# One block: mLSTM, attention and convolution mixers with squared-ReLU feed-forward

A Trainium2 kernel in Tile, and a series of changes to it. Each change is traced through the code, then its result is given.

The kernel traces its instructions through its own list scheduler: each task carries an engine, a modelled cost, a `prio` and dependencies, and the trace order follows the modelled clocks. Weights stream from HBM into eight `raw` tiles, and each is split into a rounded `hi` by ScalarE and a remainder `lo` by VectorE, five steps ahead of the matmuls that use them. Matmuls accumulate into PSUM banks of the two tags `mm` and `mx`, four slots each; `room` lets a block take banks only when every reader of the banks it replaces has been issued. Some pairs of 512-column blocks use seven products instead of eight for a K chunk: `p2`, `p3` and `p4` add to the pair's own banks, and `p1`, `p5`, `p6` and `p7` go to four shared banks that ScalarE drains. Each `done` task's `fin`, set when the last product of a bank is written, releases that bank's readers.

## The inputs

The reference program's inputs, by name, type and shape:

~~~text
x: float32 [1, 256, 2048]
norm_mix: float32 [1, 2048]
w_in: float32 [1, 2048, 6676]
b_in: float32 [1, 6676]
mlstm_conv_w: float32 [1, 4, 2048]
mlstm_conv_b: float32 [1, 2048]
mlstm_head_norm: float32 [1, 8, 128]
fox_head_norm: float32 [1, 4, 128]
conv_dw_w: float32 [1, 31, 512]
conv_dw_b: float32 [1, 512]
conv_ln_g: float32 [1, 512]
conv_ln_b: float32 [1, 512]
w_out: float32 [1, 2048, 2048]
norm_ffn: float32 [1, 2048]
w_up: float32 [1, 2048, 8192]
w_down: float32 [1, 8192, 2048]
final_norm: float32 [2048]
~~~

## The kernel

This version passes the check below. Parts that the changes do not touch are left out, as marked.

~~~python
from contextlib import ExitStack
import concourse.bass as bass
from concourse import mybir
from concourse._compat import with_exitstack
F32 = mybir.dt.float32
F32R = mybir.dt.float32r
BF = mybir.dt.bfloat16
AF = mybir.ActivationFunctionType
OP = mybir.AluOpType
AX = mybir.AxisListType
P = 128
S = 256
D = 2048
KC = D // P
HD = 128
NH = 8
NF = 4
FF = 8192
DM = 1024
DA = 512
EPS = 1e-6
RS = HD ** -0.5
C_V, C_O, C_I, C_F = 2048, 3072, 4096, 4104
C_QA, C_KA, C_VA, C_FA = 4112, 4624, 5136, 5648
C_U, C_G = 5652, 6164
NEG = -1.0e30
NG = 2 * NH + NF
@with_exitstack
def trunk(ctx: ExitStack, tc, x, norm_mix, w_in, b_in, mlstm_conv_w, mlstm_conv_b,
# ... lines 30 to 34 left out
    def pool(name, side=None, **kw):
        return tc.tile_pool(name=name, bufs=1, side=side, **kw)
# ... lines 37 to 39 left out
    def sbt(pl, shape, name, dt=F32, bufs=1, tag=None):
        return pl.tile(shape, dt, name=name, tag=tag or name, bufs=bufs)
    def bank(tag, shape=(P, 512)):
        return mm_pool.tile(list(shape), F32, name=tag, tag=tag, bufs=4)
    act, dve, pe, pool_e = nc.scalar, nc.vector, nc.tensor, nc.gpsimd
    def mul(o, l, r, start, stop):
        pe.matmul(o, l, r, start=start, stop=stop, skip_group_check=True)
    clock = dict(act=0.0, dve=0.0, pool=0.0, pe=0.0, ctl=0.0)
    queue = {e: [] for e in clock}
    LAT = 0.15
    TABLE = 1.3
    table = [None]
    class Buf:
        def __init__(self, rot):
            self.rot, self.readers, self.t, self.on = rot, [], None, False
    class Rot:
        def __init__(self, n):
            self.n, self.hist = n, []
    class Task:
        def __init__(self, eng, cost, fn, deps=(), prio=10, table=None, takes=(), uses=(), lag=0.0):
            self.eng, self.cost, self.fn, self.prio, self.table, self.lag = eng, cost, fn, prio, table, lag
            self.deps = [d for d in deps if d is not None]
            self.takes, self.fin = takes, None
            for b in uses:
                b.readers.append(self)
    def done_at(t):
        e = Task("none", 0.0, None)
        e.fin = t
        return e
    def task(*a, **kw):
        t = Task(*a, **kw)
        queue[t.eng].append(t)
        return t
    def t_act(cost, fn, *a, **kw):
        return task("act", cost, fn, *a, **kw)
    def t_dve(cost, fn, *a, **kw):
        return task("dve", cost, fn, *a, **kw)
    def t_pe(cost, fn, *a, **kw):
        return task("pe", cost, fn, *a, **kw)
    def t_pool(cost, fn, *a, **kw):
        return task("pool", cost, fn, *a, **kw)
    def t_ctl(fn, *a, **kw):
        return task("ctl", 0.0, fn, *a, **kw)
    def room(takes):
        r, more = 0.0, {}
        for b in takes:
            h = b.rot.hist
            m = len(h) + more.get(id(h), 0)
            more[id(h)] = more.get(id(h), 0) + 1
            if m >= b.rot.n:
                for u in h[m - b.rot.n].readers:
                    if u.fin is None:
                        return None
                    r = max(r, u.fin + LAT)
        return r
    def ready(t):
        r = 0.0
        for d in t.deps:
            if d.fin is None:
                return None
            r = max(r, d.fin + (0.0 if d.eng == t.eng else LAT))
        q = room(t.takes)
        return None if q is None else max(r + t.lag, q)
    def take(takes):
        for b in takes:
            b.rot.hist.append(b)
    def issue(t, r):
        e = t.eng
        queue[e].remove(t)
        take(t.takes)
        cost = t.cost
        if t.table and t.table != table[0]:
            cost += TABLE
            table[0] = t.table
        t.fn()
        t.fin = max(clock[e], r) + cost
        if e != "ctl":
            clock[e] = t.fin
    def best(e):
        now, pick = clock[e], None
        for i, t in enumerate(queue[e]):
            r = ready(t)
            if r is None:
                continue
            p = t.prio + (1.5 if t.table and t.table != table[0] else 0.0)
            key = (0, p, i, r) if r <= now + 0.02 else (1, r, p, i)
            if pick is None or key < pick[0]:
                pick = (key, t, r, max(r, now))
        return pick
    def run(until, engines=("ctl", "act", "dve", "pool")):
        while True:
            picks = [p for p in (best(e) for e in engines) if p and p[3] < until]
            if not picks:
                return
            p = min(picks, key=lambda q: q[3])
            issue(p[1], p[2])
    def force(ok):
        while not ok():
            picks = [p for p in (best(e) for e in clock) if p]
            assert picks, "no task can be issued"
            p = min(picks, key=lambda q: (q[3], q[1].prio))
            issue(p[1], p[2])
    def extras():
        while True:
            run(clock["pe"])
            p = best("pe")
            if not p or p[2] > clock["pe"] - MARGIN:
                return
            issue(p[1], p[2])
    MARGIN = 0.8
    WARM = 44
    def ca(n, ps=False):
        return 0.11 + 0.00083 * n + (0.05 if ps else 0.0)
    def cd(n):
        return 0.13 + 0.00105 * n
    def cut(c):
        return slice(c * 512, (c + 1) * 512)
    pools = {}
    def open_pool(name, side):
        g = pool(name, side, reuse_waits="tile")
        pools[name] = (g, g.__enter__())
    def close_pool(name):
        pools.pop(name)[0].__exit__(None, None, None)
    def pl(name):
        return pools[name][1]
# ... lines 165 to 168 left out
    def mx_buf():
        return Buf(mx_rot)
    RAWN = 4 * 272
    NRAW = 8
    def raw_tile():
        return sbt(base, [P, RAWN], "raw", bufs=NRAW)
    def v(ap):
        return ap.rearrange("(r p) -> r p", p=P)
    rows = {
        "p1": [("nm", v(norm_mix[0])), ("bqk", v(b_in[0:2 * DM])),
# ... lines 179 to 182 left out
               ("lg", v(conv_ln_g[0])), ("lb", v(conv_ln_b[0]))],
        "p2": [("mcw", mlstm_conv_w[0].rearrange("t (r p) -> (t r) p", p=P))],
        "p3": [("cw", conv_dw_w[0].rearrange("t (r p) -> (t r) p", p=P))],
    }
    rowp, cols, nrow, colt = {}, {}, {}, {}
# ... lines 188 to 195 left out
    def col(nm, i=0):
        name, r = cols[nm]
        return colt[name][:, r + i:r + i + 1]
# ... lines 199 to 227 left out
    def bcast(ap, n):
        return bass.AP(tensor=ap.tensor, offset=ap.offset, ap=[[0, P], [1, n]])
    nst = [0]
    def small(n=2):
        nst[0] += n
        return st[:, nst[0] - n:nst[0]]
    def rsqrt(o, i):
        pool_e.tensor_tensor(o, i, mhalf[:, 0:i.shape[1]], OP.pow)
    units = []
    class Block:
        def __init__(self, kind, w, st, key, tag="mm"):
            self.kind, self.w, self.st, self.key, self.tag = kind, w, st, key, tag
            self.n = 2 if kind == "A" else w // P
            self.bufs = [Buf(mm_rot if tag == "mm" else mx_rot) for _ in range(self.n)]
            self.done = [Task("pe", 0.0, None) for _ in range(self.n)]
            self.started = False
            self.need = {}
    def unit(b, src, c0, k0, last, gates=0, gside=None, seven=None):
        n = 4 if b.w == 512 else 8
        units.append(dict(b=b, src=src, c0=c0, ks=list(range(k0, k0 + n)), w=b.w,
                          g=gates, gside=gside, last=last, first=not b.started, seven=seven))
        b.started = True
    def block_units(b, src, c0, k0=0, nk=KC, **kw):
# ... lines 251 to 256 left out
    NHL = 5
# ... lines 258 to 261 left out
    def arrival(u, h):
        return loaded.setdefault((u, h), Task("none", 0.0, None))
    def load(n, now=0.0):
        if n >= len(sent):
            return
        u, h = sent[n]
# ... lines 268 to 270 left out
        t = raw_tile()
        m = len(d["ks"]) // 2
        w = d["w"] + d["g"]
        off = d["g"] if d["gside"] == "left" else 0
# ... lines 275 to 285 left out
    def free(u, h, users):
        freed.append(t_ctl(lambda: load(place[u, h] + NRAW, max(t.fin for t in users)), users + freed[-1:]))
# ... lines 288 to 291 left out
    SEVEN = (("p3", 0, 1), ("p1", 1, 0), ("p2", 1, 1), ("p5", 1, 0), ("p7", 0, 0), ("p6", 0, 1), ("p4", 1, 1))
# ... lines 293 to 302 left out
    def piece(u, h):
        return raws[u, h][0]
    def sum_task(i):
        s = steps[i]
        e, p = s["e"], s["p"]
        o, l, r = {"p5": ((e, 0), (e - 1, 0), (e, 0)),
                   "p7": ((e - 1, 0), (e - 1, 1), (e - 1, 0)),
                   "p6": ((e - 1, 1), (e - 1, 1), (e, 0)),
                   "p4": ((e, 1), (e, 1), (e - 1, 1))}[p]
        after = [halves[i - {"p5": 2, "p7": 3, "p6": 5, "p4": 4}[p]]] + [sums[k] for k in (i - 1, i - 2) if k in sums]
        sums[i] = t_dve(C_LO, lambda: dve.tensor_sub(piece(*o), piece(*l), piece(*r)),
                        after + [arrival(*l), arrival(*r)], prio=-1)
        return sums[i]
    def split_seven(i, deps):
        s = steps[i]
        u, h = s["u"], s["h"]
        if s["p"] in ("p5", "p7", "p6", "p4"):
            deps = deps + [sum_task(i)]
        def hi():
            hl[i] = [sbt(base, [P, 2, 512], "hi", F32R, bufs=NHL), None]
            act.activation(hl[i][0], piece(u, h), AF.Copy)
        def lo():
            hl[i][1] = sbt(base, [P, 2, 512], "lo", F32R, bufs=NHL)
            dve.tensor_sub(hl[i][1], piece(u, h), hl[i][0].bitcast(F32))
        a = his[i] = t_act(C_HI, hi, deps + [arrival(u, h), his[i - 1]], prio=-1)
        halves[i] = t_dve(C_LO, lo, [a, lo_used.get(i - NHL), halves[i - 1]], prio=-1)
        if s["p"] == "p4":
            e = s["e"]
            free(e, 0, [halves[i - 3], sums[i - 1]])
# ... lines 332 to 336 left out
    C_HI, C_LO = 1.06, 1.22
    def split_tasks(i, deps):
        if i >= len(steps):
            return
        if steps[i]["p"]:
# ... lines 342 to 344 left out
        d = units[u]
        n = len(d["ks"]) // 2
        def hi():
            hl[i] = [sbt(base, [P, n, d["w"]], "hi", F32R, bufs=NHL), None]
            act.activation(hl[i][0], raws[u, h][0], AF.Copy)
        deps = deps + [arrival(u, h)]
        prio = -1 if i >= NHL else (-2.78, -2.62, -2.22, -1.93, -1.64)[i]
        late_ = u >= U_FFN
        a = his[i] = t_act(C_HI if late_ else ca(1024), hi, deps + [his.get(i - 1)], prio=prio)
        last = [a]
        if d["g"]:
# ... lines 356 to 365 left out
        def lo():
            hl[i][1] = sbt(base, [P, n, d["w"]], "lo", F32R, bufs=NHL)
            dve.tensor_sub(hl[i][1], raws[u, h][0], hl[i][0].bitcast(F32))
        b = t_dve(C_LO if late_ else cd(1024), lo, [a, lo_used.get(i - NHL), halves.get(i - 1)], prio=prio)
        halves[i] = b
        free(u, h, [b] + last)
    def seven_matmuls(i):
# ... lines 373 to 376 left out
        ks = units[s["u"]]["ks"]
        plain = {"p1": (0, 0), "p2": (2, 0), "p4": (2, 1)}
        if g["packed"]:
            plain["p7"] = (0, 1)
        ps = {"p2": lambda: o["b"][0].bufs[0].t, "p3": lambda: o["b"][1].bufs[0].t,
              "p4": lambda: o["b"][0].bufs[1].t}.get(p, lambda: o["extra"][p].t)()
        own = p not in ("p2", "p3", "p4")
        start = own and g["first"]
        if p == "p3":
            start, o["b"][1].bufs[0].on = not o["b"][1].bufs[0].on, True
        stop = g["last"] if own else p in g["ends"]
        for ii in range(2):
            if p in plain:
# ... lines 390 to 393 left out
            else:
                m = {"p5": 0, "p6": 1, "p3": 2, "p7": 3}[p]
                if m == 3 and g["fourth"]:
                    xh, xl = (g["fourth"].t[:, v_, ii, :] for v_ in range(2))
                else:
                    xh, xl = (g["sums"]()[:, v_, m, ii, :] for v_ in range(2))
            mul(ps, xh, hi[:, ii, :], start and ii == 0, False)
            mul(ps, xh, lo[:, ii, :], False, False)
            mul(ps, xl, hi[:, ii, :], False, stop and ii == 1)
    def matmuls(i, toks):
        u, half = steps[i]["u"], steps[i]["h"]
        d = units[u]
        b = d["b"]
        w = d["w"]
        n = len(d["ks"])
        stat = b.st()
        hi, lo = hl[i]
        for ii in range(n // 2):
            kk = half * (n // 2) + ii
            k = d["ks"][kk] % KC
            s0 = d["first"] and kk == 0
            end = d["last"] if kk == n - 1 else ()
            if b.kind == "A" and i < len(FIRST) // 2:
                if ii:
                    continue
# ... lines 419 to 421 left out
                for v_, o_, t_ in ((0, 0, hi), (1, S, hi), (2, 0, lo)):
                    for q_, kq in enumerate(ks):
                        mul(b.bufs[j].t, stat[:, kq, o_ + j * P:o_ + (j + 1) * P], t_[:, q_, :],
                            s0 and v_ == 0 and q_ == 0, False)
            elif b.kind == "A":
                for j in toks:
                    xh = stat[:, k, j * P:(j + 1) * P]
                    xl = stat[:, k, S + j * P:S + (j + 1) * P]
                    ps = b.bufs[j].t
                    s0, b.bufs[j].on = not b.bufs[j].on, True
                    mul(ps, xh, hi[:, ii, :], s0, False)
                    mul(ps, xh, lo[:, ii, :], False, False)
                    mul(ps, xl, hi[:, ii, :], False, j in end)
            else:
                for f in range(w // P):
                    mul(b.bufs[f].t, hi[:, ii, f * P:(f + 1) * P], stat[:, k, :], s0, False)
        if b.kind == "B" and half:
            for kk in range(n):
                k = d["ks"][kk] % KC
# ... lines 441 to 445 left out
    def big_tile(name):
        big[name] = sbt(base, [P, KC, 2 * S], name, F32R, bufs=2, tag="act")
# ... lines 448 to 450 left out
    def join(o, b, i, bias=None, s=1.0, prio=0, deps=(), takes=()):
        t = Buf(tmp_rot)
        pb = b.bufs[i]
        def f1():
            t.t = sbt(base, [P, S], "tmp", bufs=3)
            if bias is None:
                act.activation(t.t, pb.t[:, S:2 * S], AF.Copy)
            else:
                act.activation(t.t, pb.t[:, S:2 * S], AF.Identity, bias=bias, scale=s)
        def f2():
            if s == 1.0:
                dve.tensor_add(o(), t.t, pb.t[:, 0:S])
            else:
                dve.scalar_tensor_tensor(o(), pb.t[:, 0:S], s, t.t, op0=OP.mult, op1=OP.add)
        a = t_act(ca(S, True), f1, [b.done[i], col_tasks if bias is not None else None], prio=prio - 2,
                  takes=[t], uses=[pb])
        return t_dve(cd(S), f2, [a] + list(deps), prio=prio - 2, takes=takes, uses=[pb, t])
    def cols_task(name, r0, r1, deps, prio=-3):
        b = mx_buf()
        def f1():
            b.t = bank("mx")
            pe.transpose(b.t[:, 0:r1], rowp[name][0:r1, :], ident[0:r1, 0:r1])
# ... lines 473 to 475 left out
    def warm_up():
        w = bank("mm")
        for i in range(WARM):
            pe.transpose(w[:, 0:P], ident, ident)
# ... lines 480 to 482 left out
    FIRST = ((0, 0), (1, 0), (0, 1), (1, 1))
    first_hi = Task("ctl", 0.0, lambda: None)
    SCALED = ((-3, -2.9, -1.9, -1.4), (-2.75, -2.35, -1.9, -1.4))
# ... lines 486 to 505 left out
        def f3(j=j, rs=rs):
            dve.tensor_reduce(rs, xs_stat[j], axis=AX.X, op=OP.add)
            dve.tensor_scalar(rs, rs, 1.0 / D, EPS, op0=OP.mult, op1=OP.add)
# ... lines 509 to 550 left out
    def keep_warm():
        w = wb2.t = bank("mm")
        for i in range(FILL):
            pe.transpose(w[:, 0:P], ident, ident)
    FILL = 22
# ... lines 556 to 558 left out
    def load_vb(c):
        vb[c] = sbt(pl("early"), [P, 512], "vb", bufs=2)
        nc.sync.dma_start(vb[c], bcast(b_in[c:c + 512], 512))
# ... lines 562 to 592 left out
    def x_off():
        hold["vaug"] = sbt(pl("mix"), [P, 2, NH, HD + 1], "vaug")
        hold["fqk"] = sbt(pl("mix"), [P, 4, 2, S], "fqk")
# ... lines 596 to 598 left out
    c_dve = t_dve(1.2, late_consts2, [c_pool, done_at(25.0)], prio=5)
    pc = [cols_task(n, 0, nrow[n], [params_in], prio=-2.5) for n in ("p1", "p2", "p3")]
    def bq_f():
        for i in range(4):
            dve.tensor_scalar(bq[:, i:i + 1], col("bqa", i), RS, None, op0=OP.mult)
    col_tasks = t_dve(0.4, bq_f, pc + [c_pool], prio=-2.5)
    def blk(*a, **kw):
        return Block(*a, **kw)
    def xs():
        return big["x"]
    def ys():
        return big["y"]
# ... lines 611 to 631 left out
        def o_u(c, ub=ub):
            if c == 0:
                ub.t = sbt(pl("conv"), [P, 2, S], "u")
            return ub.t[:, c, :]
        def o_g(c, gbuf=gbuf):
            if c == 0:
                gbuf.t = sbt(pl("conv"), [P, 2, S], "g")
            return gbuf.t[:, c, :]
# ... lines 640 to 667 left out
        def f1(j=j, b=b):
            b.t = bank("mx")
            for c in range(4):
                pe.transpose(b.t[:, c * P:(c + 1) * P], cacc[:, c, j * P:(j + 1) * P], ident)
        def f2(j=j, b=b):
            lnx[j] = sbt(pl("conv"), [P, DA], "lnx", tag=("u", "lnx")[j])
            act.activation(lnx[j], b.t, AF.Copy)
        def f3(j=j):
            dve.bn_stats(ln_bs[j], lnx[j])
            dve.bn_aggr(ln_mv[:, 2 * j:2 * j + 2], ln_bs[j])
            dve.tensor_scalar(ln_rs[:, j:j + 1], ln_mv[:, 2 * j + 1:2 * j + 2], EPS, None, op0=OP.add)
# ... lines 679 to 695 left out
        def f2(h=h, b=b, yb=yb):
            yb.t = sbt(pl("conv"), [P, 2, S], "g")
            for c in range(2):
                cc = 2 * h + c
                act.activation(yb.t[:, c, :], b.t[:, c * S:(c + 1) * S], AF.Silu,
                               scale=col("lg", cc), bias=col("lb", cc))
            act.activation(big["y"][:, 12 + 2 * h:14 + 2 * h, 0:S], yb.t, AF.Copy)
        def f3(h=h, yb=yb):
            o = big["y"][:, 12 + 2 * h:14 + 2 * h, :]
            dve.tensor_sub(o[:, :, S:2 * S], yb.t, o[:, :, 0:S].bitcast(F32))
# ... lines 706 to 717 left out
    for i in range(2):
# ... lines 719 to 721 left out
        if i == 0:
            U_GATE = len(units)
# ... lines 724 to 729 left out
    G = {n: sbt(pl("early"), [P, S], "g_" + n) for n in ("g", "t", "e", "u")}
    gg, gl, ge, gu = (G[n][0:68, :] for n in ("g", "t", "e", "u"))
    def gate_matmul():
        gps.t = bank("mx")
        for k in range(KC):
            mul(gps.t[0:2 * NG, :], wg[:, k, :], big["x"][:, k, :], k == 0, k == KC - 1)
    def gate_spread():
        gsum.t = bank("mx")
        mul(gsum.t[0:68, 0:S], spread, parts, True, True)
    def build_gates():
# ... lines 740 to 768 left out
        es = []
        for r, n, src, order, dep in ((64, NF, f, (0, 1, 0), d2), (0, NH, mt, (1, 0, 1), d4)):
            for i, o in enumerate(order):
                s = src[r:r + n, o * P:(o + 1) * P]
                h = em[r:r + n, i * P:(i + 1) * P]
# ... lines 774 to 777 left out
        def f_tp():
            gtp.t = bank("mx")
            for j in range(2):
                pe.transpose(gtp.t[:, j * P:(j + 1) * P], cp[:, j * P:(j + 1) * P], ident)
# ... lines 782 to 790 left out
        def f1():
            for j in range(2):
                act.activation(junk[:, 0:HD], num(j), AF.Square, accum_out=sq[:, j:j + 1])
        def f2():
            dve.tensor_mul(t, sq, r)
            dve.scalar_tensor_tensor(t, t, 1.0 / HD, r, op0=OP.mult, op1=OP.mult)
            dve.tensor_scalar(t, t, EPS, None, op0=OP.add)
# ... lines 798 to 802 left out
        def f3():
            hb.t = sbt(pl("mix"), [P, 2, HD], "hh", bufs=2)
            for j in range(2):
                act.activation(hb.t[:, j, :], num(j), AF.Copy, scale=sc[:, j:j + 1])
        a = t_act(0.6, f3, [d], prio=prio, takes=[hb], uses=[nb])
        def f4():
            tb.t = bank("mx")
            for j in range(2):
                pe.transpose(tb.t[:, j * P:(j + 1) * P], hb.t[:, j, :], ident)
# ... lines 812 to 824 left out
        def row_max():
            for j, sl in cut:
                dve.tensor_reduce(mx[:, j:j + 1], sb.t[:, sl], axis=AX.X, op=OP.max)
            dve.tensor_scalar(mx, mx, -1.0, None, op0=OP.mult)
        def expo():
            pb.t = sbt(pl("mix"), [P, 384], "pw", bufs=2)
            for j, sl in cut:
                act.activation(pb.t[:, sl], sb.t[:, sl], AF.Exp, bias=mx[:, j:j + 1], accum_out=sm[:, j:j + 1])
        def p_tr():
            ptb.t = bank("mx")
            for i in range(3):
                pe.transpose(ptb.t[:, i * P:(i + 1) * P], pb.t[:, i * P:(i + 1) * P], ident)
        def p_copy():
            ptc.t = sbt(pl("mix"), [P, 384], "pt", bufs=2)
            act.activation(ptc.t, ptb.t[:, 0:384], AF.Copy)
# ... lines 840 to 852 left out
        def put(tb, p):
            return split_pair("y", NH + h, tb, 0, lambda: col("fn", h), [p, col_tasks], prio)
# ... lines 855 to 886 left out
        def o_o(c):
            if c == 0:
                ob.t = sbt(pl("qko"), [P, 2, S], "mo", bufs=2)
            return ob.t[:, c, :]
# ... lines 891 to 910 left out
        def expo():
            wb.t = sbt(pl("mix"), [P, 384], "pw", bufs=2)
            act.activation(wb.t[:, 0:S], eb.t[:, 0:S], AF.Exp, bias=colp[:, 0, h:h + 1])
            act.activation(wb.t[:, S:384], eb.t[:, S:384], AF.Exp, bias=colp[:, 1, h:h + 1])
        def weigh():
            swb.t = sbt(pl("mix"), [P, 384], "pt", bufs=2)
            dve.scalar_tensor_tensor(swb.t, sb.t[:, 0:384], RS, wb.t, op0=OP.mult, op1=OP.mult)
# ... lines 918 to 923 left out
        def den():
            return nb.t[:, 0:2 * n].rearrange("p (j n) -> p j n", j=2)[:, :, HD]
        def inv():
            dve.tensor_max(r, r, colp[:, :, 32 + h])
            dve.reciprocal(r, r)
# ... lines 929 to 936 left out
            def f1():
                y.t = sbt(base, [P, S], "tmp", bufs=3)
                dve.scalar_tensor_tensor(y.t, tb.t[:, 0:S], col("hn", h), ob.t[:, i, :],
                                         op0=OP.mult, op1=OP.mult)
            d = t_dve(0.42, f1, [p, sg], prio=prio, takes=[y], uses=[tb, ob])
            o = big["y"][:, h, :]
            a = t_act(ca(S), lambda: act.activation(o[:, 0:S], y.t, AF.Copy), [d], prio=prio, uses=[y])
            return t_dve(cd(S), lambda: dve.tensor_sub(o[:, S:2 * S], y.t, o[:, 0:S].bitcast(F32)), [a],
                         prio=prio, uses=[y])
        chunk["y", h] = head_out(lambda j: nb.t[:, j * n:j * n + HD], nb, r, rt, p, prio, put)
    for h in range(NF):
        fox(h, 6 + 0.5 * h)
    def open_qko():
        close_pool("early")
        open_pool("qko", "left")
        for n in range(2):
            xpad[n] = sbt(pl("qko"), [P, 2, 3 + S], "xpad%d" % n)
            pool_e.memset(xpad[n][:, :, 0:3], 0.0)
    qko_open = Task("ctl", 0.0, open_qko, list(va_t) + [gate_es, gate_col])
    queue["ctl"].append(qko_open)
    for p in range(4):
        bl = [block_units(blk("B", 256, xs, "x"), w_in, c + 256 * p) for c in (0, DM, C_O)]
        mlstm_pair(p, bl, 8 + 2 * p)
    U_OUT = len(units)
    YS = 2
    ob = [blk("A", 512, ys, "y") for _ in range(4)]
    for c in range(2):
        for k in (8, 0):
            unit(ob[c], w_out, 512 * c, k, ())
    for c in range(2):
        for k in (12, 4):
            unit(ob[c], w_out, 512 * c, k, (0, 1) if k == 4 else ())
    def pair_units(b0, b1, src, c0, k0, sv, swap, g_of):
        r = [c for c in range(4) if c not in sv]
        order = [w + str(c) for c in r for w in "xy"]
        for n, c in enumerate(sv):
            order.insert(2 * n + 3 if 3 in sv else 3 * n + 2, "s%d" % c)
        if swap:
            order[0:2] = order[1::-1]
        for n, w in enumerate(order):
            c = int(w[1])
            k = k0 + 4 * c
            rest = "".join(order[n + 1:])
            if w[0] == "s":
                g = dict(first=c == sv[0], last=c == sv[-1], c=c,
                         ends=(() if "x" in rest or "s" in rest else ("p2", "p4")) +
                              (() if "y" in rest or "s" in rest else ("p3",)), **g_of(c))
                unit(b1, src, c0 + 512, k, (), seven=(0, g))
                unit(b0, src, c0, k, (), seven=(1, g))
            else:
                b = (b0, b1)[w[0] == "y"]
                end = () if w[0] in rest else (0, 1) if "s" not in rest else (1,) if w[0] == "y" else ()
                unit(b, src, c0 + 512 * (w[0] == "y"), k, end)
    SHARED = ("p1", "p5", "p6", "p7")
    def seven_of(b0, b1, tag, stat, q):
        return dict(b=(b0, b1), tag=tag, hid=stat, q=q,
                    extra={x: Buf(mx_rot if tag == "mx" else mm_rot) for x in SHARED},
                    done={x: Task("pe", 0.0, None) for x in SHARED})
    xsum, acc = {}, {}
    oy = seven_of(ob[2], ob[3], "mx", ys, "y")
    pair_units(ob[2], ob[3], w_out, 1024, 0, (YS,), False,
               lambda c: dict(o=oy, sums=lambda: xsum["y"], packed=False, fourth=None))
    U_FFN = len(units)
    x2 = {}
    ss2, rs2, t2 = small(8), small(2), small(2)
    def open_x2():
        close_pool("conv")
        open_pool("x2", "right")
        x2[0] = sbt(pl("x2"), [P, 2, D], "x2t")
        for j in range(2):
            nc.sync.dma_start(x2[0][:, j, :], x[j * P:(j + 1) * P, :])
    x2_open = t_ctl(open_x2, conv_end)
    def open_late():
        close_pool("qko")
        close_pool("mix")
        open_pool("late", "left")
    late_open = t_ctl(open_late, [chunk["y", c] for c in range(KC)])
    def square_sum(c, j, deps, prio=2):
        return t_act(0.65, lambda: act.activation(junk[:, 0:512], x2[0][:, j, cut(c)], AF.Square,
                                                  accum_out=ss2[:, 4 * j + c:4 * j + c + 1]), deps, prio=prio)
    z_rot, zz_rot = Rot(2), Rot(2)
    def x_sums(key, c, pk, wb, d, d_lo, prev, fourth=None):
        pr = -0.95 if fourth else -1.85
        zb = Buf(z_rot)
        m = 3 if pk or fourth else 4
        def f1():
            zb.t = sbt(pl("late"), [P, 4, S], "z", bufs=2).rearrange("p m (i t) -> p m i t", i=2)
            t = zb.t
            b11, b21, b12, b22 = (wb.t[:, 2 * k:2 * k + 2, j * P:(j + 1) * P] for k in range(2) for j in range(2))
            dve.tensor_add(t[:, 0], b21, b22)
            dve.tensor_sub(t[:, 1], t[:, 0], b11)
            dve.tensor_sub(t[:, 2], b12, t[:, 1])
            dve.tensor_sub(t[:, 3], b11, b21)
        def f2():
            t = xsum[key] = sbt(pl("late"), [P, 2, m, 2, P], "xsums%d" % (1 if fourth else c), F32R)
            act.activation(t[:, 0], zb.t[:, 0:m], AF.Copy)
        def f3():
            dve.tensor_sub(xsum[key][:, 1], zb.t[:, 0:m], xsum[key][:, 0].bitcast(F32))
        d = t_dve(4 * cd(256), f1, [d] + prev, prio=pr, takes=[zb], uses=[wb])
        a = t_act(ca(256 * m), f2, [d] + prev, prio=pr, uses=[zb])
        r = [t_dve(cd(256 * m), f3, [a], prio=pr, uses=[zb])]
        if fourth:
            def at(o):
                return fourth.t[:, o // S]
            def f4():
                fourth.t = sbt(pl("late"), [P, 2, 2, P], "zz", F32R, bufs=2)
                act.activation(at(0), zb.t[:, 3], AF.Copy)
            a = t_act(ca(256), f4, [a], prio=pr, uses=[zb], takes=[fourth])
            r.append(t_dve(cd(256), lambda: dve.tensor_sub(at(S), zb.t[:, 3], at(0).bitcast(F32)), [a], prio=pr,
                           uses=[zb]))
        if pk:
            def at(o):
                return big["hid"][:, 4 * c:4 * c + 2, o + P:o + S]
            a = t_act(ca(256), lambda: act.activation(at(0), zb.t[:, 3], AF.Copy), [a, d_lo], prio=pr, uses=[zb])
            r.append(t_dve(cd(256), lambda: dve.tensor_sub(at(S), zb.t[:, 3], at(0).bitcast(F32)), [a], prio=pr,
                           uses=[zb]))
        return r
    y_sh = {}
    def y_seven():
        yb = Buf(zz_rot)
        ks = slice(4 * YS, 4 * YS + 4)
        def whole():
            yb.t = sbt(pl("late"), [P, 4, S], "zz", bufs=2)
            dve.tensor_add(yb.t, big["y"][:, ks, 0:S].bitcast(F32), big["y"][:, ks, S:2 * S].bitcast(F32))
        d = t_dve(cd(1024), whole, [late_open], prio=-0.9, takes=[yb])
        chunk["sumsy", YS] = x_sums("y", YS, False, yb, d, None, [])
        got = []
        for m, p in enumerate(SHARED):
            def f1(m=m, p=p):
                if m == 0:
                    acc["y"] = sbt(pl("late"), [P, 4, 512], "acc0")
                act.activation(acc["y"][:, m, :], oy["extra"][p].t, AF.Copy)
            got.append(t_act(ca(512, True), f1, [oy["done"][p], late_open] + got[-1:], prio=-0.6,
                             uses=[oy["extra"][p]]))
        for o, l, r, j, c, t in ((2, 2, 0, 0, 2, 0), (3, 3, 2, 1, 2, 3), (2, 2, 1, 0, 3, 2), (1, 1, 3, 1, 3, 1)):
            def f2(o=o, l=l, r=r, j=j, c=c, t=t):
                a = acc["y"]
                dve.tensor_add(a[:, o, :], a[:, l, :], a[:, r, :])
                dve.tensor_add(x2[0][:, j, cut(c)], x2[0][:, j, cut(c)], a[:, t, :])
            got.append(t_dve(2 * cd(512), f2, got[-1:] + [x2_open], prio=-0.5))
            y_sh[c, j] = got[-1]
    y_seven()
    sq_t = []
    h_big = t_ctl(lambda: big_tile("h"), [])
    for c in range(4):
        b = ob[c]
        ad = [t_dve(cd(512), lambda j=j, b=b, c=c: dve.tensor_add(
            x2[0][:, j, cut(c)], x2[0][:, j, cut(c)], b.bufs[j].t), [b.done[j], x2_open], prio=-2, uses=[b.bufs[j]])
            for j in range(2)]
        sq_t += [square_sum(c, j, [ad[j], y_sh.get((c, j))]) for j in range(2)]
        ad += [y_sh.get((c, j)) for j in range(2)]
        for i2 in range(2):
            tb = mx_buf()
            def f(c=c, i2=i2, tb=tb):
                tb.t = bank("mx")
                for i in range(2):
                    for j in range(2):
                        k = 4 * c + 2 * i2 + i
                        pe.transpose(tb.t[:, i * S + j * P:i * S + (j + 1) * P],
                                     x2[0][:, j, k * P:(k + 1) * P], ident)
            p = t_pe(0.45, f, ad, prio=-1, takes=[tb])
            for i in range(2):
                k = 4 * c + 2 * i2 + i
                chunk["h", k] = split_pair("h", k, tb, i * S, lambda k=k: col("nf", k), [p, h_big, late_open], -1.5)
    def f_rs():
        dve.tensor_reduce(t2, ss2.rearrange("p (j c) -> p j c", j=2), axis=AX.X, op=OP.add)
        dve.tensor_scalar(t2, t2, 1.0 / D, EPS, op0=OP.mult, op1=OP.add)
        dve.reciprocal(rs2, t2)
    rs_t = t_dve(0.5, f_rs, sq_t, prio=1)
    hid_big = t_ctl(lambda: big_tile("hid"), [late_open])
    GROUPS = {(q, p): ((1, 2), (1,))[p] if q < 3 else ((2, 3), ())[p] for q in range(4) for p in range(2)}
    def packed(q, c):
        return all(c in GROUPS[q, p] for p in range(2))
    def fn_in():
        x2["fn"] = sbt(pl("late"), [P, D], "fnb")
        nc.sync.dma_start(x2["fn"], bcast(final_norm, D))
    def add_up(p, q, o, fin):
        ts, both = [late_open], []
        for m, x in enumerate(("p1", "p5", "p6", "p7")):
            if q and m % 2 == 0:
                wb = Buf(zz_rot)
            def f(m=m, x=x):
                if (p, 0) not in acc:
                    acc[p, 0] = sbt(pl("late"), [P, 4, 512], "acc0") if p == 0 else \
                        sbt(pl("late"), [P, D], "fnb").rearrange("p (m n) -> p m n", m=4)
                act.activation(acc[p, 0][:, m, :], o["extra"][x].t, AF.Copy)
            def f1(m=m, x=x, wb=wb if q else None):
                if m % 2 == 0:
                    wb.t = sbt(pl("late"), [P, 4, S], "zz", bufs=2).rearrange("p (m h) t -> p m (h t)", m=2)
                act.activation(wb.t[:, m % 2, :], o["extra"][x].t, AF.Copy)
            def f2(m=m, wb=wb if q else None):
                t = acc[p, 0][:, m - 1:m + 1, :]
                dve.tensor_add(t, t, wb.t)
            ts.append(t_act(0.6, f1 if q else f, [o["done"][x]] + ts[-1:], prio=-0.8,
                            takes=[wb] if q and m % 2 == 0 else [], uses=[o["extra"][x]], lag=1.5))
            if q and m % 2:
                both.append(t_dve(1.22, f2, [ts[-1]] + both, prio=-0.6, uses=[wb]))
        ts += both
        if not fin:
            return []
        def g(i):
            a1, a5, a6, a7 = (acc[p, 0][:, m, :] for m in range(4))
            def out(j, c, t):
                dve.scalar_tensor_tensor(x2[0][:, j, cut(c)], t, rs2[:, j:j + 1], x2[0][:, j, cut(c)],
                                         op0=OP.mult, op1=OP.add)
            if i == 0:
                dve.tensor_add(a6, a6, a1)
# ... lines 1144 to 1157 left out
    def gather(b, c):
        zb = Buf(z_rot)
        def f1(j):
            if j == 0:
                zb.t = sbt(pl("late"), [P, 4, S], "z", bufs=2).rearrange("p (j h) t -> p j (h t)", j=2)
            act.activation(zb.t[:, j, :], b.bufs[j].t, AF.Copy, scale=rs2[:, j:j + 1])
        a = [late_open]
# ... lines 1165 to 1169 left out
    def x2_ap(j, sl):
        return lambda: x2[0][:, j, sl]
# ... lines 1172 to 1174 left out
    for q in range(4):
        t0, t1 = (("mm", "mx"), ("mx", "mm"))[q % 2]
        for c in range(4):
            b = block_units(blk("B", 512, lambda: big["h"], "h", (t0, t1)[c % 2]), w_up, 2048 * q + 512 * c)
            zb, wb = Buf(z_rot), Buf(zz_rot)
            def o_z(i, zb=zb):
                if i == 0:
                    zb.t = sbt(pl("late"), [P, 4, S], "z", bufs=2)
                return zb.t[:, i, :]
            js = [late_open]
            for i in range(4):
                js.append(join(lambda i=i, o_z=o_z: o_z(i), b, i, takes=[zb] if i == 0 else [], deps=[js[-1]]))
            def f1(zb=zb, wb=wb):
                wb.t = sbt(pl("late"), [P, 4, S], "zz", bufs=2)
                dve.scalar_tensor_tensor(wb.t, zb.t, 0.0, zb.t, op0=OP.max, op1=OP.mult)
            d = done_zz = t_dve(cd(1024), f1, js[1:], prio=-1.9, takes=[wb], uses=[zb])
# ... lines 1191 to 1196 left out
            for i in range(4):
                chunk["hid%d" % q, 4 * c + i] = d
            if c in GROUPS[q, 0]:
                chunk["sumshid%d" % q, c] = x_sums(c, c, packed(q, c), wb, done_zz, d, prev,
                                                     own if c == 3 else None)
        hid_readers = []
        def down(c, tg):
            return blk("A", 512, lambda: big["hid"], "hid%d" % q, tg)
        bs, shared = {}, {}
        for p in range(2):
            sv = GROUPS[q, p]
            if not sv:
                for c in (2, 3):
                    bs[c] = block_units(down(c, t1), w_down, 512 * c, KC * q)
                continue
            b0, b1 = bs[2 * p], bs[2 * p + 1] = down(2 * p, t0), down(2 * p + 1, t0)
            o = seven_of(b0, b1, t1, lambda: big["hid"], "hid%d" % q)
            pair_units(b0, b1, w_down, 1024 * p, KC * q, sv, p == 1,
                       lambda c: dict(o=o, sums=lambda: xsum[c], packed=packed(q, c), fourth=own if c == 3 else None))
            got = add_up(p, q, o, q == (3, 2)[p])
            for i, t in enumerate(got):
                shared[2 * p + i // 2, i % 2] = t
            if p == 1 and got:
                fn_t = t_ctl(fn_in, got)
        for c in range(4):
# ... lines 1222 to 1227 left out
            for j in range(2):
                if c == 3:
                    continue
                d = moved or t_dve(cd(512), lambda j=j, b=b, c=c: dve.scalar_tensor_tensor(
                    x2[0][:, j, cut(c)], b.bufs[j].t, rs2[:, j:j + 1], x2[0][:, j, cut(c)],
                    op0=OP.mult, op1=OP.add), [b.done[j], rs_t], prio=-2, uses=[b.bufs[j]])
                if c < 3:
                    a = t_act(0.65, lambda j=j, c=c: act.activation(
                        junk[:, 0:512], x2[0][:, j, cut(c)], AF.Square, scale=D ** -0.5,
                        accum_out=ss3[:, 4 * j + c:4 * j + c + 1]), [d, shared.get((c, j))], prio=-2)
                    fsq[j].append(a)
                    fin_t[j].append(t_dve(cd(512), lambda j=j, c=c: dve.tensor_mul(
# ... lines 1240 to 1244 left out
        def f0(j=j, pre=pre):
            dve.tensor_reduce(pre, ss3[:, 4 * j:4 * j + 3], axis=AX.X, op=OP.add)
            dve.tensor_scalar(pre, pre, EPS, None, op0=OP.add)
# ... lines 1248 to 1265 left out
            def f2(j=j, c=c, v=v):
                o = x2[0][:, j, cut(c)]
                if c % 2:
                    act.activation(o, o, AF.Copy, scale=v)
                    nc.scalar.dma_start(out[j * P:(j + 1) * P, cut(c)], o)
                else:
                    dve.tensor_scalar(o, o, v, None, op0=OP.mult)
                    nc.sync.dma_start(out[j * P:(j + 1) * P, cut(c)], o)
            task(("dve", "act")[c % 2], 0.6, f2, [r, fin_t[j][c]], prio=-1)
    NU = len(units)
    NS = len(steps)
    FFN_STEP = [i for i in range(NS) if steps[i]["u"] >= U_FFN][0]
    items = [(i, (j,)) for i, j in FIRST] + [(i, (0, 1)) for i in range(len(FIRST) // 2, NS - 4)]
    for j in range(2):
        items += [(i, (j,)) for i in range(NS - 4, NS)]
# ... lines 1281 to 1288 left out
    for i, toks in items:
        u, half = steps[i]["u"], steps[i]["h"]
        d = units[u]
        if steps[i]["p"]:
            p, o, g = steps[i]["p"], steps[i]["o"], steps[i]["g"]
            new = [o["extra"][p]] if p in o["extra"] and g["first"] else []
            if p == "p3" and not o["b"][1].bufs[0].on:
                new = o["b"][1].bufs
            need = [halves[i]] + chunk["sums" + o["q"], g["c"]] + [chunk[d["b"].key, k % KC] for k in d["ks"]]
            force(lambda: all(t.fin is not None for t in need) and room(new) is not None)
            start = max([clock["pe"], room(new)] + [t.fin + LAT for t in need])
            take(new)
# ... lines 1301 to 1303 left out
            clock["pe"] = start + 1.36
            if p in o["extra"] and g["last"]:
                o["done"][p].fin = clock["pe"]
            if p in g["ends"]:
                o["b"][p == "p3"].done[p == "p4"].fin = clock["pe"]
            split_tasks(i + NHL, [done_at(clock["pe"])])
            extras()
            continue
        b = d["b"]
        if not gates_built and u >= U_GATE - 1:
            es, cl = build_gates()
            def f_es():
                pass
# ... lines 1317 to 1322 left out
            gates_built = True
        m = len(d["ks"]) // 2
        key = b.key
        need = [his[i]] if b.kind == "B" and not half else [halves[i - 1], halves[i]] if b.kind == "B" else [halves[i]]
        if len(toks) == 1 and i < len(FIRST) // 2:
            key += str(toks[0])
            need = [his[i], halves[i], x_second]
        need += [chunk[key, k % KC] for k in d["ks"][half * m:(half + 1) * m]]
        first = b.bufs[0].t is None
        force(lambda: all(t.fin is not None for t in need) and (not first or room(b.bufs) is not None))
        if key != b.key:
            del need[1:3]
        start = max([clock["pe"]] + [t.fin + LAT for t in need])
# ... lines 1336 to 1345 left out
        else:
            clock["pe"] = start + (1.36 if i >= FFN_STEP else 1.3) * len(toks)
        if half == 1:
            for f in d["last"]:
                if b.kind == "B" or f in toks:
                    b.done[f].fin = clock["pe"]
        if toks[-1] and i < NS - 4:
            e = done_at(clock["pe"])
            if b.kind == "B" and not half:
                lo_used[i] = Task("none", 0.0, None)
            elif b.kind == "B":
                lo_used[i - 1].fin = clock["pe"] - 0.9
            split_tasks(i + NHL, [e])
        extras()
    force(lambda: not any(queue.values()))
    for name in ("late", "x2"):
        close_pool(name)
_INS = ['x', 'norm_mix', 'w_in', 'b_in', 'mlstm_conv_w', 'mlstm_conv_b', 'mlstm_head_norm',
        'fox_head_norm', 'conv_dw_w', 'conv_dw_b', 'conv_ln_g', 'conv_ln_b', 'w_out', 'norm_ffn',
        'w_up', 'w_down', 'final_norm']
_OUTS = [((1, 256, 2048), 'float32')]
def kernel(**inputs):
# ... lines 1368 to 1374 left out
    for name in _INS:
        a = _np.ascontiguousarray(inputs[name])
        arrays[f"in_{name}_dram"] = a
        args.append(nc.dram_tensor(f"in_{name}_dram", a.shape, _mybir.dt.from_np(a.dtype), kind="ExternalInput").ap())
    for i, (shape, dtype) in enumerate(_OUTS):
        dt = _mybir.dt.from_np(_np.dtype(dtype))
        args.append(nc.dram_tensor(f"out_{i}_dram", shape, dt, kind="ExternalOutput").ap())
    with _tile.TileContext(nc) as tc:
        trunk(tc, *args)
    r = _run(nc, [arrays], core_ids=[0])
    got = tuple(r.results[0][f"out_{i}_dram"] for i in range(len(_OUTS)))
    return got[0]
~~~

## The check

Each version is built for the chip and then run in the instruction-level simulator with its race detector on. The run must end, and the outputs must be finite and agree with the reference within bounds. A version can fail by a data race (a PSUM bank conflict among them), a semaphore race, a deadlock, NaN or inf, wrong values, a read of memory that it has not written, or a refusal by the build. The simulator fills memory that was never written with NaN and refuses most reads of bytes that still belong to an earlier tile. Tile gives a tile its slot at its first write; tiles of one tag take their slots in the order in which the code first writes them, while other ready work may be reordered; a deadlock over slots is found when the kernel is built.

## Change 1, to the kernel above

~~~diff
--- before.py
+++ after.py
@@ -979,8 +979,7 @@
             rest = "".join(order[n + 1:])
             if w[0] == "s":
                 g = dict(first=c == sv[0], last=c == sv[-1], c=c,
-                         ends=(() if "x" in rest or "s" in rest else ("p2", "p4")) +
-                              (() if "y" in rest or "s" in rest else ("p3",)), **g_of(c))
+                         ends=(() if "x" in rest else ("p2", "p4")) + (() if "y" in rest else ("p3",)), **g_of(c))
                 unit(b1, src, c0 + 512, k, (), seven=(0, g))
                 unit(b0, src, c0, k, (), seven=(1, g))
             else:
@@ -1104,7 +1103,7 @@
         dve.reciprocal(rs2, t2)
     rs_t = t_dve(0.5, f_rs, sq_t, prio=1)
     hid_big = t_ctl(lambda: big_tile("hid"), [late_open])
-    GROUPS = {(q, p): ((1, 2), (1,))[p] if q < 3 else ((2, 3), ())[p] for q in range(4) for p in range(2)}
+    GROUPS = {(q, p): ((1, 2), (1, 2))[p] if q < 3 else ((2, 3), ())[p] for q in range(4) for p in range(2)}
     def packed(q, c):
         return all(c in GROUPS[q, p] for p in range(2))
     def fn_in():
~~~

The change makes both column pairs in groups `q` < 3 use seven-product units for chunks 1 and 2, and drops the `"s" in rest` tests from `ends`. Two things are to be checked: whether every `xsums2` tile fits its slot at either value of `m`, and whether `ends` names `p2`, `p4` and `p3` only in the last unit that adds to their banks, for every `sv`.

`x_sums` gives `xsums2` the shape `[P, 2, m, 2, P]` in `F32R`, which is 2048 * m bytes per partition. `m` is 4 for the key `"y"` and for `q` = 3, where `GROUPS[3, 1]` is empty and `packed` is false; it is 3 for `q` < 3. The tag's one slot is sized to its largest tile, 8192 bytes, so both values fit.

For `sv` of (2, 3) the order is x0, y0, x1, s2, y1, s3. At `s2` the rest is "y1s3", which holds no "x", so `ends` is ("p2", "p4") there, and `s3` names both again. `s2` therefore sets `done[0]` and `done[1]` of `b0` while `s3` has yet to add to both banks.

The copy of bank `j` in `gather` waits on `b.done[j]` and `rs_t`, with `prio=-2` against the splits' -1. Between the two `p2` steps, and between the two `p4` steps, lie 5.44 for y1 and six steps of 1.36, and `extras` writes the copy of bank 0 in the first span and that of bank 1 in the second. They read the banks without `s3`'s products, so columns 0 to 511 come out wrong.

Verdict: it gives wrong values.

Result: the version gave wrong values.

~~~text
output 0 (1, 256, 2048): relative error 1.240e-01 (under 2e-2 is asked for); farthest at (0, 154, 49): -0.7662169933319092 for 4.44602108001709
~~~

## Change 2, to the kernel above

~~~diff
--- before.py
+++ after.py
@@ -970,7 +970,7 @@
         r = [c for c in range(4) if c not in sv]
         order = [w + str(c) for c in r for w in "xy"]
         for n, c in enumerate(sv):
-            order.insert(2 * n + 3 if 3 in sv else 3 * n + 2, "s%d" % c)
+            order.insert(2 * n + 3 if 3 in sv else 2 * n + 2 if swap else 3 * n + 2, "s%d" % c)
         if swap:
             order[0:2] = order[1::-1]
         for n, w in enumerate(order):
@@ -1028,7 +1028,8 @@
             dve.tensor_sub(t[:, 2], b12, t[:, 1])
             dve.tensor_sub(t[:, 3], b11, b21)
         def f2():
-            t = xsum[key] = sbt(pl("late"), [P, 2, m, 2, P], "xsums%d" % (1 if fourth else c), F32R)
+            n = 4 if c == 2 else m
+            t = xsum[key] = sbt(pl("late"), [P, 2, n, 2, P], "xsums%d" % (1 if fourth else c), F32R)[:, :, 0:m]
             act.activation(t[:, 0], zb.t[:, 0:m], AF.Copy)
         def f3():
             dve.tensor_sub(xsum[key][:, 1], zb.t[:, 0:m], xsum[key][:, 0].bitcast(F32))
@@ -1104,7 +1105,7 @@
         dve.reciprocal(rs2, t2)
     rs_t = t_dve(0.5, f_rs, sq_t, prio=1)
     hid_big = t_ctl(lambda: big_tile("hid"), [late_open])
-    GROUPS = {(q, p): ((1, 2), (1,))[p] if q < 3 else ((2, 3), ())[p] for q in range(4) for p in range(2)}
+    GROUPS = {(q, p): ((1, 2), (1, 2))[p] if q < 3 else ((2, 3), ())[p] for q in range(4) for p in range(2)}
     def packed(q, c):
         return all(c in GROUPS[q, p] for p in range(2))
     def fn_in():
~~~

The change extends the second pair in groups `q` < 3 to chunks 1 and 2, places its `s` units at `2 * n + 2`, and allocates `xsums2` with four entries, sliced to `m`. Two things are to be checked: whether `ends` and `end` mark each bank's last product in the new order, and whether every reader of `hid` chunks 8 and 9 expects the halves `packed` overwrites.

With `swap` and `sv` of (1, 2), inserts at 2 and 4 and the exchange give y0, x0, s1, x3, s2, y3. At `s1` the rest holds "x" and "y", so `ends` is empty. At `s2` the rest is "y3", so `ends` is ("p2", "p4"): `s2` is the last unit that adds to `b0`, and x3 gets `end` of () because "s" is in its rest. y3 is the last to add to `b1` and gets (0, 1). y0 and x0 precede `s1`, so `p2`, `p3` and `p4` add to started banks. The pairs without `swap` keep their positions.

`packed(q, 2)` is now true for `q` < 3, so `x_sums` writes `zb.t[:, 3]` over columns 128 to 255 and 384 to 511 of `hid` chunks 8 and 9. Both pairs have `r` of [0, 3], so no direct x2 or y2 unit reads them. `g["packed"]` sets `plain["p7"]` to (0, 1), the overwritten half; `p5`, `p6` and `p3` use entries 0 to 2 of the sliced sums. For `q` = 3 `packed` is false, `m` is 4 for chunk 2, and the direct blocks read unaltered chunks.

Verdict: it passes the check.

Result: the version passed the check.

## Change 3, on top of change 2

~~~diff
--- before.py
+++ after.py
@@ -970,7 +970,7 @@
         r = [c for c in range(4) if c not in sv]
         order = [w + str(c) for c in r for w in "xy"]
         for n, c in enumerate(sv):
-            order.insert(2 * n + 3 if 3 in sv else 2 * n + 2 if swap else 3 * n + 2, "s%d" % c)
+            order.insert(2 * n + 3 if 3 in sv else 3 * n + 2, "s%d" % c)
         if swap:
             order[0:2] = order[1::-1]
         for n, w in enumerate(order):
~~~

The change returns the second pair's `s` units to position `3 * n + 2`, so for `sv` of (1, 2) unit `s2` follows `y3`. Two things are to be checked: whether `ends` and `end` still set each `done` after its bank's last matmul, and whether the shared banks closed by `s2` can be drained before the next group's `w_up` blocks take them.

With `sv` of (1, 2) the second pair becomes y0, x0, s1, x3, y3, s2. At `s1` the rest holds "x" and "y", so `ends` is empty. x3 gets `end` of (), and y3, with only "s2" after it, gets (1,): bank 1 of `b1` receives nothing from a seven unit, so it is complete there. At `s2` the rest is empty and `ends` names `p2`, `p4` and `p3`. In `s2` each adds once, to bank 0 and bank 1 of `b0` and bank 0 of `b1`, and each `done` is set after that product.

The shared banks enter their rotation as `p1`, `p5`, `p7`, `p6`, and the next group's first `w_up` block has the same tag and takes four. `room` raises `m` by one per buffer, so it tests all four entries. `force` issues ScalarE drains until each has a `fin`; their inputs are the `done` tasks set in `s2`, the preceding drain and, for `q` > 0, a `zz` tile that earlier VectorE adds free. No drain waits on the new block, so no circle forms.

Verdict: it passes the check.

Result: the version passed the check.

## Change 4, on top of change 2

~~~diff
--- before.py
+++ after.py
@@ -1105,7 +1105,7 @@
         dve.reciprocal(rs2, t2)
     rs_t = t_dve(0.5, f_rs, sq_t, prio=1)
     hid_big = t_ctl(lambda: big_tile("hid"), [late_open])
-    GROUPS = {(q, p): ((1, 2), (1, 2))[p] if q < 3 else ((2, 3), ())[p] for q in range(4) for p in range(2)}
+    GROUPS = {(q, p): ((1, 2), (1,))[p] if q < 3 else ((2, 3), ())[p] for q in range(4) for p in range(2)}
     def packed(q, c):
         return all(c in GROUPS[q, p] for p in range(2))
     def fn_in():
~~~

The change returns the second pair in groups `q` < 3 to chunk 1 alone, keeping the new insert position and the four-entry `xsums2` allocation. Two things are to be checked: whether `hid` chunks 8 and 9 stay unpacked for the direct `x2` and `y2` units, and whether the order built for `sv` of (1,) gives each bank its right first and last product.

`GROUPS[q, 1]` is (1,) for `q` < 3, so `packed(q, 2)` is false and `packed(q, 1)` true. For chunk 2 `x_sums` takes `m` of 4 and skips the `if pk:` writes, so `hid` chunks 8 and 9 keep both token halves for the direct x2 and y2 units. The first pair's `s2` finds its `p7` operand in entry 3 of the sums, which the slice `0:m` includes because `n` and `m` are both 4. Chunk 1 is packed, and neither pair has a direct x1 or y1 unit, since `r` is [0, 3] and [0, 2, 3].

For `sv` of (1,) the only `n` is 0, so `2 * n + 2` gives position 2, and after the swap the order is y0, x0, s1, x2, y2, x3, y3. y0 and x0 start their own banks, so `p3`, `p2` and `p4` add. `s1` is both `first` and `last`, so it starts the shared banks and sets their `done`. Its rest holds "x" and "y", which leaves `ends` empty; x3 and y3 each get (0, 1).

Verdict: it passes the check.

Result: the version passed the check.

## Change 5, on top of change 2

~~~diff
--- before.py
+++ after.py
@@ -81,13 +81,11 @@
     def t_ctl(fn, *a, **kw):
         return task("ctl", 0.0, fn, *a, **kw)
     def room(takes):
-        r, more = 0.0, {}
+        r = 0.0
         for b in takes:
             h = b.rot.hist
-            m = len(h) + more.get(id(h), 0)
-            more[id(h)] = more.get(id(h), 0) + 1
-            if m >= b.rot.n:
-                for u in h[m - b.rot.n].readers:
+            if len(h) >= b.rot.n:
+                for u in h[len(h) - b.rot.n].readers:
                     if u.fin is None:
                         return None
                     r = max(r, u.fin + LAT)
@@ -970,7 +968,7 @@
         r = [c for c in range(4) if c not in sv]
         order = [w + str(c) for c in r for w in "xy"]
         for n, c in enumerate(sv):
-            order.insert(2 * n + 3 if 3 in sv else 2 * n + 2 if swap else 3 * n + 2, "s%d" % c)
+            order.insert(3 * n + 2 if c < 3 and 3 not in sv else 2 * n + 3, "s%d" % c)
         if swap:
             order[0:2] = order[1::-1]
         for n, w in enumerate(order):
@@ -979,8 +977,7 @@
             rest = "".join(order[n + 1:])
             if w[0] == "s":
                 g = dict(first=c == sv[0], last=c == sv[-1], c=c,
-                         ends=(() if "x" in rest or "s" in rest else ("p2", "p4")) +
-                              (() if "y" in rest or "s" in rest else ("p3",)), **g_of(c))
+                         ends=(() if "x" in rest else ("p2", "p4")) + (() if "y" in rest else ("p3",)), **g_of(c))
                 unit(b1, src, c0 + 512, k, (), seven=(0, g))
                 unit(b0, src, c0, k, (), seven=(1, g))
             else:
~~~

The change drops same-call counting from `room`, rewrites the `s` insert position, and removes the `"s" in rest` tests from `ends`. Two things are to be checked: whether each block's banks have had all earlier readers issued where the build needs it, and whether no `s` unit after the one that `ends` marks still adds to that bank, for `sv` of (2, 3) included.

For `q` = 0 the second pair runs y0, x0, s1, x3, y3, s2, and the `w_up` block of `q` = 1 follows with tag `mx`. Its four banks replace the shared ones, taken as `p1`, `p5`, `p7`, `p6`; `room` now tests the `p1` bank four times. The drains run `p1`, `p5`, `p6`, `p7` with `lag=1.5` and cost 0.6, so after the `p6` matmuls the last two start no sooner than 1.65 and 3.75. Only `p4`'s 1.36 lies between, so the block is written first.

Banks `f` = 0 and 1 get the drained slots; `f` = 2 waits while `p6` and `p7` hold the rest. This step i and the next four hold all five `hi` slots. The sixth `hi`, `prio=-1` against the drains' -0.8, goes ahead of them on ScalarE. It waits for step i's matmuls, they for the drains behind it.

For (2, 3), `ends` names `p2` and `p4` at `s2` before `s3` adds; the build stops earlier.

Verdict: it deadlocks.

Result: the version deadlocked.

~~~text
DeadlockException: Deadlock detected!
Tile hi_5778 (needed by I-5779, InstActivation from kernel.py::347) is waiting for a slot of tag 'hi' (without tag= or offset=, a tile's tag is its name) of pool 'base' (bufs=5); all of that tag's slots are held by hi_5691, hi_5701, hi_5707, hi_5719, hi_5726.
Tile mx_5736 (needed by I-5740, InstMatmult from kernel.py::46) is waiting for a slot of tag 'mx' (without tag= or offset=, a tile's tag is its name) of pool 'mm' (bufs=4); all of that tag's slots are held by mx_5523, mx_5538, mx_5734, mx_5735.
Tile raw_5794 (needed by I-5795, InstDMACopy from kernel.py::276) is waiting for a slot of tag 'raw' (without tag= or offset=, a tile's tag is its name) of pool 'base' (bufs=8); all of that tag's slots are held by raw_5667, raw_5683, raw_5705, raw_5717, raw_5724, raw_5730, raw_5748, raw_5751.
[cut]
~~~
